# Reordering the per-head output normalisation against the convolution gating on the vector engine in the GLA mixer

A Trainium2 kernel in raw Bass, reviewed for correctness before it was run.

## The reference

~~~python
import jax, jax.numpy as jnp
from jax import lax
import numpy as np
D_MODEL = 1024
BATCH = 1
SEQ = 512
DEPTH = 1
N_MEM = 256
XATTN_HEADS = 4
XATTN_HEAD_DIM = D_MODEL // XATTN_HEADS
D_FF = 2816
GLA_HEADS = 4
GLA_DK = 64
GLA_DV = 128
GLA_KEY_W = GLA_HEADS * GLA_DK
GLA_VAL_W = GLA_HEADS * GLA_DV
GATE_RANK = 16
GATE_TAU = 16.0
CHUNK = 64
CONV_W = 512
CONV_K = 3
D_MIX = GLA_VAL_W + CONV_W
EPS = 1e-6
IN_SPLITS = (GLA_KEY_W, GLA_KEY_W, GLA_VAL_W, GLA_VAL_W, GATE_RANK, GATE_RANK,
             CONV_W, CONV_W, CONV_W)
D_IN = sum(IN_SPLITS)
def rms_norm(x, g):
    xf = x.astype(jnp.float32)
    y = xf * lax.rsqrt(jnp.mean(xf * xf, axis=-1, keepdims=True) + EPS)
    return (y * g.astype(jnp.float32)).astype(x.dtype)
def swiglu(h, w_gate, w_up, w_down):
    return (jax.nn.silu(h @ w_gate) * (h @ w_up)) @ w_down
def gla_chunked(q, k, v, g):
    b_, h_, s_, dk = q.shape
    dv = v.shape[-1]
    n = s_ // CHUNK
    q = q.reshape(b_, h_, n, CHUNK, dk)
    k = k.reshape(b_, h_, n, CHUNK, dk)
    v = v.reshape(b_, h_, n, CHUNK, dv)
    bcum = jnp.cumsum(g.reshape(b_, h_, n, CHUNK, dk), axis=3)
    b_last = bcum[:, :, :, -1:, :]
    q_in = q * jnp.exp(bcum)
    k_in = k * jnp.exp(-bcum)
    mask = jnp.tril(jnp.ones((CHUNK, CHUNK), dtype=bool))
    att = jnp.einsum('bhncd,bhnmd->bhncm', q_in, k_in)
    att = jnp.where(mask, att, 0.0)
    o_intra = jnp.einsum('bhncm,bhnmv->bhncv', att, v)
    k_st = k * jnp.exp(b_last - bcum)
    d_state = jnp.einsum('bhncd,bhncv->bhndv', k_st, v)
    decay = jnp.exp(b_last[:, :, :, 0, :])
    def step(state, inp):
        dec, ds = inp
        return dec[..., None] * state + ds, state
    init = jnp.zeros((b_, h_, dk, dv), jnp.float32)
    _, states = lax.scan(step, init, (jnp.moveaxis(decay, 2, 0), jnp.moveaxis(d_state, 2, 0)))
    states = jnp.moveaxis(states, 0, 2)
    o_inter = jnp.einsum('bhncd,bhndv->bhncv', q_in, states)
    return (o_intra + o_inter).reshape(b_, h_, s_, dv)
def low_rank_log_gate(z, w2, b2):
    zf = z.astype(jnp.float32) @ w2.astype(jnp.float32) + b2.astype(jnp.float32)
    lg = jax.nn.log_sigmoid(zf) / GATE_TAU
    bsz, s_ = z.shape[0], z.shape[1]
    return lg.reshape(bsz, s_, GLA_HEADS, GLA_DK).transpose(0, 2, 1, 3)
def to_heads(t, nh):
    bsz, s_, w = t.shape
    return t.reshape(bsz, s_, nh, w // nh).transpose(0, 2, 1, 3)
def token_mixing(h, w_in, gf_w, gf_b, gb_w, gb_b, gla_norm, conv_w, conv_b, w_out):
    bsz, s_, _ = h.shape
    proj = h @ w_in
    idx = np.cumsum(IN_SPLITS)[:-1].tolist()
    q, k, v, r, zf, zb, bg, cg, xv = jnp.split(proj, idx, axis=-1)
    qh = to_heads(q, GLA_HEADS).astype(jnp.float32) * (GLA_DK ** -0.5)
    kh = to_heads(k, GLA_HEADS).astype(jnp.float32)
    vh = to_heads(v, GLA_HEADS).astype(jnp.float32)
    g_fwd = low_rank_log_gate(zf, gf_w, gf_b)
    g_bwd = low_rank_log_gate(zb, gb_w, gb_b)
    o_fwd = gla_chunked(qh, kh, vh, g_fwd)
    flip = lambda t: jnp.flip(t, axis=2)
    o_bwd = flip(gla_chunked(flip(qh), flip(kh), flip(vh), flip(g_bwd)))
    o = o_fwd + o_bwd
    o = o * lax.rsqrt(jnp.mean(o * o, axis=-1, keepdims=True) + EPS)
    o = o * gla_norm.astype(jnp.float32).reshape(GLA_HEADS, 1, GLA_DV)
    o = o.transpose(0, 2, 1, 3).reshape(bsz, s_, GLA_VAL_W).astype(h.dtype)
    a_out = o * jax.nn.silu(r)
    u = cg * xv
    u_prev = jnp.pad(u[:, :-1], ((0, 0), (1, 0), (0, 0)))
    u_next = jnp.pad(u[:, 1:], ((0, 0), (0, 1), (0, 0)))
    conv = conv_w[0] * u_prev + conv_w[1] * u + conv_w[2] * u_next + conv_b
    c_out = bg * conv
    return jnp.concatenate([a_out, c_out], axis=-1) @ w_out
def memory_cross_attention(h, m, w_q, w_kv, w_o):
    q = to_heads(h @ w_q, XATTN_HEADS)
    kv = m @ w_kv
    k, v = jnp.split(kv, 2, axis=-1)
    k = to_heads(k, XATTN_HEADS)
    v = to_heads(v, XATTN_HEADS)
    s = jnp.einsum('bhsd,bhmd->bhsm', q.astype(jnp.float32), k.astype(jnp.float32))
    p = jax.nn.softmax(s * (XATTN_HEAD_DIM ** -0.5), axis=-1)
    o = jnp.einsum('bhsm,bhmd->bhsd', p, v.astype(jnp.float32)).astype(h.dtype)
    bsz, _, s_, _ = o.shape
    o = o.transpose(0, 2, 1, 3).reshape(bsz, s_, D_MODEL)
    return o @ w_o
def first_inputs(seed: int = 0) -> dict:
    key = jax.random.key(seed)
    ks = iter(jax.random.split(key, 40))
    def dense(shape, fan_in):
        return jax.random.normal(next(ks), shape, jnp.float32) * (fan_in ** -0.5)
    def gain(shape):
        return 1.0 + 0.02 * jax.random.normal(next(ks), shape, jnp.float32)
    def small(shape, scale=0.02, offset=0.0):
        return offset + scale * jax.random.normal(next(ks), shape, jnp.float32)
    L = DEPTH
    return {
        "x": jax.random.normal(next(ks), (BATCH, SEQ, D_MODEL), jnp.float32),
        "mem": jax.random.normal(next(ks), (BATCH, N_MEM, D_MODEL), jnp.float32),
        "ffn1_norm": gain((L, D_MODEL)),
        "ffn1_w_gate": dense((L, D_MODEL, D_FF), D_MODEL),
        "ffn1_w_up": dense((L, D_MODEL, D_FF), D_MODEL),
        "ffn1_w_down": dense((L, D_FF, D_MODEL), D_FF),
        "mix_norm": gain((L, D_MODEL)),
        "w_in": dense((L, D_MODEL, D_IN), D_MODEL),
        "gate_fwd_w": dense((L, GATE_RANK, GLA_KEY_W), GATE_RANK),
        "gate_fwd_b": small((L, GLA_KEY_W), 0.5, 1.0),
        "gate_bwd_w": dense((L, GATE_RANK, GLA_KEY_W), GATE_RANK),
        "gate_bwd_b": small((L, GLA_KEY_W), 0.5, 1.0),
        "gla_norm": gain((L, GLA_VAL_W)),
        "conv_w": dense((L, CONV_K, CONV_W), CONV_K),
        "conv_b": small((L, CONV_W)),
        "w_out": dense((L, D_MIX, D_MODEL), D_MIX),
        "xattn_norm": gain((L, D_MODEL)),
        "mem_norm": gain((L, D_MODEL)),
        "xattn_w_q": dense((L, D_MODEL, D_MODEL), D_MODEL),
        "xattn_w_kv": dense((L, D_MODEL, 2 * D_MODEL), D_MODEL),
        "xattn_w_o": dense((L, D_MODEL, D_MODEL), D_MODEL),
        "ffn2_norm": gain((L, D_MODEL)),
        "ffn2_w_gate": dense((L, D_MODEL, D_FF), D_MODEL),
        "ffn2_w_up": dense((L, D_MODEL, D_FF), D_MODEL),
        "ffn2_w_down": dense((L, D_FF, D_MODEL), D_FF),
        "final_norm": gain((D_MODEL,)),
    }
def first_block(x, mem, ffn1_norm, ffn1_w_gate, ffn1_w_up, ffn1_w_down, mix_norm, w_in,
              gate_fwd_w, gate_fwd_b, gate_bwd_w, gate_bwd_b, gla_norm, conv_w, conv_b,
              w_out, xattn_norm, mem_norm, xattn_w_q, xattn_w_kv, xattn_w_o,
              ffn2_norm, ffn2_w_gate, ffn2_w_up, ffn2_w_down, final_norm):
    for l in range(DEPTH):
        x = x + 0.5 * swiglu(rms_norm(x, ffn1_norm[l]), ffn1_w_gate[l], ffn1_w_up[l], ffn1_w_down[l])
        x = x + token_mixing(rms_norm(x, mix_norm[l]), w_in[l], gate_fwd_w[l], gate_fwd_b[l],
                             gate_bwd_w[l], gate_bwd_b[l], gla_norm[l], conv_w[l], conv_b[l], w_out[l])
        x = x + memory_cross_attention(rms_norm(x, xattn_norm[l]), rms_norm(mem, mem_norm[l]),
                                       xattn_w_q[l], xattn_w_kv[l], xattn_w_o[l])
        x = x + 0.5 * swiglu(rms_norm(x, ffn2_norm[l]), ffn2_w_gate[l], ffn2_w_up[l], ffn2_w_down[l])
    return rms_norm(x, final_norm)
DEPTH_2 = 2
N_MIXERS = 2
N_META = 16
N_HEADS = 16
QK_NOPE_DIM = 64
QK_ROPE_DIM = 32
QK_HEAD_DIM = QK_NOPE_DIM + QK_ROPE_DIM
V_HEAD_DIM = 64
Q_LORA_RANK = 384
KV_LORA_RANK = 256
ROPE_THETA = 10000.0
Q_BLOCK = 128
POOL_WINDOWS = (2, 4, 8, 16)
N_POOL_GROUPS = len(POOL_WINDOWS)
POOL_GROUP_DIM = D_MODEL // N_POOL_GROUPS
CONV_WIDTH = 3
NORM_EPS = 1e-6
N_MLA_LAYERS = len(range(0, DEPTH_2, N_MIXERS))
N_POOL_LAYERS = DEPTH_2 - N_MLA_LAYERS
def rmsnorm(x, g):
    xf = x.astype(jnp.float32)
    y = xf * lax.rsqrt(jnp.mean(xf * xf, axis=-1, keepdims=True) + NORM_EPS)
    return (y * g.astype(jnp.float32)).astype(x.dtype)
def rope_tables(length):
    inv = 1.0 / (ROPE_THETA ** (jnp.arange(0, QK_ROPE_DIM, 2, dtype=jnp.float32) / QK_ROPE_DIM))
    ang = jnp.arange(length, dtype=jnp.float32)[:, None] * inv[None, :]
    return jnp.cos(ang), jnp.sin(ang)
def apply_rope(x, cos, sin):
    xf = x.astype(jnp.float32)
    x1, x2 = jnp.split(xf, 2, axis=-1)
    c = cos[None, :, None, :]
    s = sin[None, :, None, :]
    return jnp.concatenate([x1 * c - x2 * s, x2 * c + x1 * s], axis=-1).astype(x.dtype)
def mla_mixer(h, w_dqkv, q_norm, w_uq, kv_norm, w_ukv, w_o, cos, sin):
    B, L, _ = h.shape
    a = h @ w_dqkv
    c_q, c_kv, k_rope = jnp.split(a, [Q_LORA_RANK, Q_LORA_RANK + KV_LORA_RANK], axis=-1)
    c_q = rmsnorm(c_q, q_norm)
    c_kv = rmsnorm(c_kv, kv_norm)
    q = (c_q @ w_uq).reshape(B, L, N_HEADS, QK_HEAD_DIM)
    q = jnp.concatenate([q[..., :QK_NOPE_DIM], apply_rope(q[..., QK_NOPE_DIM:], cos, sin)], axis=-1)
    kv = (c_kv @ w_ukv).reshape(B, L, N_HEADS, QK_NOPE_DIM + V_HEAD_DIM)
    k_nope, v = jnp.split(kv, [QK_NOPE_DIM], axis=-1)
    k_rope = apply_rope(k_rope[:, :, None, :], cos, sin)
    k = jnp.concatenate([k_nope, jnp.broadcast_to(k_rope, (B, L, N_HEADS, QK_ROPE_DIM))], axis=-1)
    scale = QK_HEAD_DIM ** -0.5
    outs = []
    for start in range(0, L, Q_BLOCK):
        end = start + Q_BLOCK
        qb = q[:, start:end]
        kb = k[:, :end]
        vb = v[:, :end]
        s = jnp.einsum('bqhd,bkhd->bhqk', qb, kb).astype(jnp.float32) * scale
        mask = jnp.arange(start, end)[:, None] >= jnp.arange(end)[None, :]
        s = jnp.where(mask[None, None], s, -jnp.inf)
        p = jax.nn.softmax(s, axis=-1).astype(vb.dtype)
        outs.append(jnp.einsum('bhqk,bkhd->bqhd', p, vb))
    o = jnp.concatenate(outs, axis=1).reshape(B, L, N_HEADS * V_HEAD_DIM)
    return o @ w_o
def pool_mixer(h, w_group, scale):
    B, L, D = h.shape
    hf = h.astype(jnp.float32).reshape(B, L, N_POOL_GROUPS, POOL_GROUP_DIM)
    csum = jnp.cumsum(hf, axis=1)
    t = jnp.arange(1, L + 1, dtype=jnp.float32)
    means = []
    for g, w in enumerate(POOL_WINDOWS):
        cg = csum[:, :, g, :]
        prev = jnp.pad(cg[:, :L - w], ((0, 0), (w, 0), (0, 0)))
        cnt = jnp.minimum(t, float(w))[None, :, None]
        means.append((cg - prev) / cnt)
    pooled = jnp.stack(means, axis=2)
    mixed = (pooled - hf).astype(h.dtype)
    y = jnp.einsum('blgc,gcd->blgd', mixed, w_group).reshape(B, L, D)
    return y * scale
def conv_ffn(h, w_up, conv_w, conv_b, w_down):
    L = h.shape[1]
    u = h @ w_up
    up = jnp.pad(u, ((0, 0), (CONV_WIDTH - 1, 0), (0, 0)))
    u = conv_b + sum(conv_w[j] * up[:, j:j + L] for j in range(CONV_WIDTH))
    gate, val = jnp.split(u, 2, axis=-1)
    return (jax.nn.silu(gate) * val) @ w_down
def second_inputs(seed: int = 0) -> dict:
    key = jax.random.key(seed)
    ks = jax.random.split(key, 24)
    f32 = jnp.float32
    def nrm(k, shape, fan_in):
        return jax.random.normal(k, shape, f32) * (fan_in ** -0.5)
    def gain(k, shape, s=0.05):
        return 1.0 + s * jax.random.normal(k, shape, f32)
    return {
        "x": jax.random.normal(ks[0], (BATCH, SEQ, D_MODEL), f32),
        "meta_tokens": jax.random.normal(ks[1], (N_META, D_MODEL), f32),
        "norm_mix_pre": gain(ks[2], (DEPTH_2, D_MODEL)),
        "norm_mix_post": gain(ks[3], (DEPTH_2, D_MODEL)),
        "norm_ffn_pre": gain(ks[4], (DEPTH_2, D_MODEL)),
        "norm_ffn_post": gain(ks[5], (DEPTH_2, D_MODEL)),
        "mla_w_dqkv": nrm(ks[6], (N_MLA_LAYERS, D_MODEL, Q_LORA_RANK + KV_LORA_RANK + QK_ROPE_DIM), D_MODEL),
        "mla_q_norm": gain(ks[7], (N_MLA_LAYERS, Q_LORA_RANK)),
        "mla_w_uq": nrm(ks[8], (N_MLA_LAYERS, Q_LORA_RANK, N_HEADS * QK_HEAD_DIM), Q_LORA_RANK),
        "mla_kv_norm": gain(ks[9], (N_MLA_LAYERS, KV_LORA_RANK)),
        "mla_w_ukv": nrm(ks[10], (N_MLA_LAYERS, KV_LORA_RANK, N_HEADS * (QK_NOPE_DIM + V_HEAD_DIM)), KV_LORA_RANK),
        "mla_w_o": nrm(ks[11], (N_MLA_LAYERS, N_HEADS * V_HEAD_DIM, D_MODEL), N_HEADS * V_HEAD_DIM),
        "pool_w_group": nrm(ks[12], (N_POOL_LAYERS, N_POOL_GROUPS, POOL_GROUP_DIM, POOL_GROUP_DIM), POOL_GROUP_DIM),
        "pool_scale": gain(ks[13], (N_POOL_LAYERS, D_MODEL), 0.1),
        "ffn_w_up": nrm(ks[14], (DEPTH_2, D_MODEL, 2 * D_FF), D_MODEL),
        "ffn_conv_w": nrm(ks[15], (DEPTH_2, CONV_WIDTH, 2 * D_FF), CONV_WIDTH),
        "ffn_conv_b": 0.01 * jax.random.normal(ks[16], (DEPTH_2, 2 * D_FF), f32),
        "ffn_w_down": nrm(ks[17], (DEPTH_2, D_FF, D_MODEL), D_FF),
    }
def second_block(x, meta_tokens, norm_mix_pre, norm_mix_post, norm_ffn_pre, norm_ffn_post,
              mla_w_dqkv, mla_q_norm, mla_w_uq, mla_kv_norm, mla_w_ukv, mla_w_o,
              pool_w_group, pool_scale, ffn_w_up, ffn_conv_w, ffn_conv_b, ffn_w_down):
    B, S, D = x.shape
    L = N_META + S
    L_pad = -(-L // Q_BLOCK) * Q_BLOCK
    meta = jnp.broadcast_to(meta_tokens.astype(x.dtype)[None], (B, N_META, D))
    h = jnp.concatenate([meta, x, jnp.zeros((B, L_pad - L, D), x.dtype)], axis=1)
    cos, sin = rope_tables(L_pad)
    for i in range(DEPTH_2):
        j = i // N_MIXERS
        a = rmsnorm(h, norm_mix_pre[i])
        if i % N_MIXERS == 0:
            m = mla_mixer(a, mla_w_dqkv[j], mla_q_norm[j], mla_w_uq[j], mla_kv_norm[j],
                          mla_w_ukv[j], mla_w_o[j], cos, sin)
        else:
            m = pool_mixer(a, pool_w_group[j], pool_scale[j])
        h = h + rmsnorm(m, norm_mix_post[i])
        f = conv_ffn(rmsnorm(h, norm_ffn_pre[i]), ffn_w_up[i], ffn_conv_w[i], ffn_conv_b[i], ffn_w_down[i])
        h = h + rmsnorm(f, norm_ffn_post[i])
    return h[:, N_META:L]
def setup_inputs(seed=0):
    out = dict(first_inputs(seed))
    for name, value in second_inputs(seed + 1).items():
        if name != "x":
            out[name + "_2"] = value
    return out
def reference(
    x, mem, ffn1_norm, ffn1_w_gate, ffn1_w_up, ffn1_w_down, mix_norm, w_in, gate_fwd_w,
    gate_fwd_b, gate_bwd_w, gate_bwd_b, gla_norm, conv_w, conv_b, w_out, xattn_norm, mem_norm,
    xattn_w_q, xattn_w_kv, xattn_w_o, ffn2_norm, ffn2_w_gate, ffn2_w_up, ffn2_w_down,
    final_norm, meta_tokens_2, norm_mix_pre_2, norm_mix_post_2, norm_ffn_pre_2, norm_ffn_post_2,
    mla_w_dqkv_2, mla_q_norm_2, mla_w_uq_2, mla_kv_norm_2, mla_w_ukv_2, mla_w_o_2,
    pool_w_group_2, pool_scale_2, ffn_w_up_2, ffn_conv_w_2, ffn_conv_b_2, ffn_w_down_2,
):
    x = first_block(
        x, mem, ffn1_norm, ffn1_w_gate, ffn1_w_up, ffn1_w_down, mix_norm, w_in, gate_fwd_w,
        gate_fwd_b, gate_bwd_w, gate_bwd_b, gla_norm, conv_w, conv_b, w_out, xattn_norm,
        mem_norm, xattn_w_q, xattn_w_kv, xattn_w_o, ffn2_norm, ffn2_w_gate, ffn2_w_up,
        ffn2_w_down, final_norm,
    )
    return second_block(
        x, meta_tokens_2, norm_mix_pre_2, norm_mix_post_2, norm_ffn_pre_2, norm_ffn_post_2,
        mla_w_dqkv_2, mla_q_norm_2, mla_w_uq_2, mla_kv_norm_2, mla_w_ukv_2, mla_w_o_2,
        pool_w_group_2, pool_scale_2, ffn_w_up_2, ffn_conv_w_2, ffn_conv_b_2, ffn_w_down_2,
    )
_drawn_inputs = setup_inputs
def setup_inputs(seed=0):
    import zlib
    import numpy as np
    out = dict(_drawn_inputs(seed))
    spreads = {}
    factors = {'ffn1_norm': 3.031,
     'gla_norm': 5.481,
     'conv_b': 3.444,
     'xattn_norm': 8.0,
     'mem_norm': 7.861,
     'ffn2_norm': 5.431,
     'ffn_conv_b_2': 5.291}
    for name, (base, spread) in spreads.items():
        noise = np.random.default_rng([zlib.crc32(name.encode()), seed]).standard_normal(out[name].shape)
        drawn = base * np.exp(spread * noise) if base else spread * noise
        out[name] = __import__('jax').numpy.asarray(drawn.astype(out[name].dtype))
    for name, factor in factors.items():
        out[name] = (out[name] * factor).astype(out[name].dtype)
    return out
~~~

## The kernel before

This version failed with a data race:

~~~text
RaceCondition: Single-core race (core 0)
WRITE(ms) without proper synchronization with prior op READ(ms) which is Activation instruction #434, but this WRITE is only synchronized with Activation instructions through #431.
Prior Instruction I-3709 : ACT Activation wait:S[dve_mix]>=31 out=[dt.float32@post_t_set+536:[[1608, 128], [1, 512]]] in=[dt.float32@ms_set:[[536, 128], [1, 512]], 0, 1, 0] func=ActivationFunctionType.Ln  update:S[act_step]++1
Current Instruction I-22266 : DVE TensorScalarPtr wait:S[pe_mix]>=17 out=[dt.float32@ms_set:[[536, 128], [1, 512]]] in=[dt.float32@PS1_set+512:[[1024, 128], [1, 512]], 0.0078125, 0.000001] op0=AluOpType.mult reverse0=False op1=AluOpType.add reverse1=False apply_transpose=False is_tensor_scalar_addr=False is_scalar_tensor_tensor=False is_tensor_tensor_scan=False negate_second_output=False  update:S[dve_mix]++1
~~~

Parts that the change does not touch are left out, as marked.

~~~python
from contextlib import ExitStack
import numpy as np
import concourse.bass as bass
from concourse import mybir
F32 = mybir.dt.float32
F32R = mybir.dt.float32r
U32 = mybir.dt.uint32
ALU = mybir.AluOpType
ACT = mybir.ActivationFunctionType
AX = mybir.AxisListType
P = 128
D = 1024
KD = D // P
S1 = 512
META = 16
S2 = S1 + META
ROW = 576
NEAR = META - 4
S3 = S2 - NEAR
LAST_AT = 64 - (META - NEAR)
CW = S2 // 2
QW = (NEAR + S3 // 2, S3 // 2)
KPAD = 5 * P
F = 2816
FT = F // P
PARTS = ((0, 8), (8, 8), (16, 6))
SEVEN_PARTS = ((0, 6), (6, 8), (14, 8))
EPS = 1e-6
MEM = 256
XH_HEADS, XHD = 4, 256
GH, GDK, GDV, CHUNK = 4, 64, 128, 64
NCH = S1 // CHUNK
MH, NOPE, ROPE, VD = 16, 64, 32, 64
QL, KVL = 384, 256
MLA_SCALE = float((NOPE + ROPE) ** -0.5)
WINDOWS = (2, 4, 8, 16)
RAW, SPLIT = 4, 2
SLOT = 8 * P
NEG = -float(2 ** 127)
LOG_EXP_SET = 6
C_ID, C_ONE, C_MF, C_MB, C_NEG, C_NEGM, C_DUP, C_ROPE, C_COR, C_RST = 0, 128, 256, 384, 512, 640, 656, 784, 1312, 1376
C_MINUS, C_QUARTER, C_END = 1888, 2016, 2144
GROUP_ROWS = (
# ... lines 44 to 121 left out
def program(nc, ctx, A, out):
    def sb(name, shape, dt=F32, scope=ctx):
        return scope.enter_context(nc.sbuf_tensor(name, shape, dt))
    def sem(name):
        return ctx.enter_context(nc.semaphore(name))
    sb("line_room", [P, 32])
    X = sb("X", [P, KD, S2])
    XHI = sb("XHI", [P, KD, ROW], F32R)
    XLO = sb("XLO", [P, KD, ROW], F32R)
# ... lines 131 to 163 left out
    M = sb("M", [P, KD, S2], scope=ffn_scope)
# ... lines 165 to 203 left out
    state = sb("state", [P, 4, NCH, GDV], scope=mix_c)
    att = sb("att", [P, 2, 2, S1], scope=mix_c)
    o_gla = sb("o_gla", [P, 2, S1], scope=mix_c)
    o_sq = sb("o_sq", [P, 2, S1], scope=mix_c)
# ... lines 208 to 289 left out
    NT = S1 // P
# ... lines 291 to 294 left out
    QA, QB = slice(0, QW[0]), slice(QW[0], S2)
    LIVE, LA = slice(NEAR, S2), slice(NEAR, QW[0])
    SQM = [flat(sq)[:, i * QW[0]:(i + 1) * QW[0]] for i in range(2)]
    ws_row = ws[:, :, :, :].rearrange("p a b s -> p (a b s)")
    SQA = [ws_row[:, i * QW[0]:(i + 1) * QW[0]] for i in range(KD - 1)] + [SQM[0]]
    SQC = [ws_row[:, i * S3:(i + 1) * S3] for i in range(4)]
    SQD = SQC + [flat(pa)[:, i * S3:(i + 1) * S3] for i in range(4)]
    SQB = [flat(sq)[:, 2 * QW[0]:2 * QW[0] + QW[1]], flat(sq)[:, 2 * QW[0] + QW[1]:2 * S2], acc[:, 0:QW[1]],
           acc[:, QW[1]:2 * QW[1]], fin_rn[:, 0:QW[1]]]
    PS = [ctx.enter_context(nc.psum_tensor(f"PS{i}", [P, 2, 512], F32)) for i in range(4)]
# ... lines 305 to 413 left out
    O_Q, O_K, O_V, O_R, O_Z = 0, 256, 512, 1024, 1536
    O_BG, O_CG, O_XV = 1568, 2080, 2592
# ... lines 416 to 431 left out
    HW = NOPE + ROPE
    mla_units = [straight(tiled(w_dqkv, KD, P * i, P), KD) for i in range(5)]
    mla_units += [straight(tiled(w_dqkv, KD, QL + KVL - NOPE, HW), KD, P, "rotary")]
    VH = 4
# ... lines 436 to 443 left out
    SEGS = []
    PHASE = {}
# ... lines 446 to 456 left out
    FLAT = []
# ... lines 458 to 463 left out
    NUNITS = len(FLAT)
    def raw_view(n, u):
        return raw[:, n % RAW, 0:u.kt * u.raw_cols].rearrange("p (k m) -> p k m", k=u.kt)
    O_OUT = PHASE["mla"] + 6 + 3 * MH // 4
    HELD = {O_OUT + 2 + i: (so_hi[:, i, :], so_lo[:, i, :]) for i in range(6)}
    HELD.update({PHASE["cffn0"] + i: (sc_hi[:, i, :], sc_lo[:, i, :]) for i in range(4)})
    MIX_HELD = PHASE["mix"] + 27
    HELD[MIX_HELD] = wo_hi[:, :], wo_lo[:, :]
    XAT_HELD = PHASE["xat"] + 3 * KD + 2
# ... lines 473 to 483 left out
    SEVENS = []
# ... lines 485 to 494 left out
    LAST = NUNITS - PARTS[-1][1]
# ... lines 496 to 562 left out
    LO_BY_POOL = {0: 1, 3: 2, 6: 3}
    LO_BY_DVE = {1: 1, 2: 2, 4: 3, 5: 4}
    SUM_OF = {1: 1, 2: 2, 4: 3, 5: 4}
# ... lines 566 to 600 left out
    SNAP = [post_t[:, i, 0:256] for i in range(3)]
    GATE_TILES = g_buf[:, 0:S1], g_conv[:, 0:S1]
    UP_TILES = u_buf[:, 0:S1], u_conv[:, 0:S1]
    HALF_A, HALF_B = slice(0, 256), slice(256, 512)
# ... lines 605 to 742 left out
    PE_SUMMED = (S_POOL, S_POOLP, S_CF1)
# ... lines 744 to 821 left out
    G_PRE = [gain_of("norm_mix_pre_2", i) for i in range(2)]
    G_POST = [gain_of("norm_mix_post_2", i) for i in range(2)]
    G_FPRE = [gain_of("norm_ffn_pre_2", i) for i in range(2)]
    G_FPOST = [gain_of("norm_ffn_post_2", i) for i in range(2)]
    GROUP_SIZES = [sum(r for _, _, r in group) for group in GROUP_ROWS]
# ... lines 827 to 837 left out
    ROW_LOADS = row_loads()
    ACT_ROWS = 10
    FIRST_HALVES = {0: (0, 0), 1: (1, 0), 3: (0, 1), 4: (1, 1)}
# ... lines 841 to 983 left out
    EARLY = 3
    PAIRED = 5
    NEXT = META - NEAR
    HELD_K = 2
# ... lines 988 to 1219 left out
    FORMS_AT = {(1, 0): (0,), (1, 1): (1,), (2, 0): (2,), (2, 1): (3,)}
# ... lines 1221 to 1537 left out
                    dve_rows_read(dve, n, pi, nt, n_down)
                else:
                    dve.wait_ge(lo_done, 2 * (LAST + 4))
                    dve_low(dve, LAST + 4, 0)
                    dve_low(dve, LAST + 4, 1)
            elif n == N_DOWN:
                dve_join(dve, link, n_down)
            elif n + KD in seven_of:
                down(0)
                down(1)
            else:
                run_loop(dve, 2, down)
            n_down = n
            n += KD
    def by_half(ap):
        return ap.rearrange("p (c w) -> p c w", c=2)
    def act_out(act):
        def square(t, c):
            dve_end.wait(act, ("f", t, c))
            cs = slice(c * 512, (c + 1) * 512)
            act_end.inc(nc.scalar.activation(f_sq[:, t % 2, cs], M_tok[:, t, cs], ACT.Square, accum_out=f_sum[:, t, c:c + 1]),
                        ("q", t, c))
        def root(t):
            dve_end.wait(act, ("ms", t))
            act_end.inc(act_rsqrt(act, sd[:, t:t + 1], ms[:, t:t + 1]), ("root", t))
        def x_rows(t, pair):
            turned.wait(act, ("x_out", t))
            act_end.inc(nc.scalar.activation(by_half(out_tok[:, t, :]), PS[pair][:, :, :], ACT.Copy), ("x_out", t))
        square(0, 0)
        square(0, 1)
        root(0)
        x_rows(0, tile_pair(0))
        square(1, 0)
        square(1, 1)
        root(1)
        x_rows(1, tile_pair(1))
        square(2, 0)
        square(2, 1)
        x_rows(2, tile_pair(0))
        root(2)
        square(3, 0)
        x_rows(3, tile_pair(2))
        square(3, 1)
        root(3)
    def dve_out(dve, link):
        def added(t, c):
            turned.wait(dve, ("f", t, c))
            if t == 0 and c == 0:
                dve.wait_ge(unit_read, PHASE["cffn1"] + 48)
                dve.wait_ge(gain_row_in, 16)
            cs = slice(c * 512, (c + 1) * 512)
            dve_end.inc(nc.vector.tensor_tensor(M_tok[:, t, cs], PS[tile_pair(t)][:, c, :], M_tok[:, t, cs], ALU.add), ("f", t, c))
            dve_end.wait(dve, ("f", t, c))
            dve_end.inc(nc.vector.tensor_tensor(f_gain[:, t % 2, cs], M_tok[:, t, cs], gain_row[:, cs], ALU.mult), ("g", t, c))
        def mean(t):
            act_end.wait(dve, ("q", t, 1))
            link(nc.vector.tensor_tensor(f_sum[:, t, 2:3], f_sum[:, t, 0:1], f_sum[:, t, 1:2], ALU.add))
            dve_end.inc(nc.vector.tensor_scalar(ms[:, t:t + 1], f_sum[:, t, 2:3], 1.0 / D, EPS, ALU.mult, ALU.add), ("ms", t))
        def scale(t):
            act_end.wait(dve, ("root", t))
            newton(link, rn[:, t:t + 1], ms[:, t:t + 1], rt[:, t:t + 1], sd[:, t:t + 1])
            act_end.wait(dve, ("x_out", t))
            dve_end.wait(dve, ("g", t, 1))
        def rows_out(t, c):
            cs = slice(c * 512, (c + 1) * 512)
            nc.vector.scalar_tensor_tensor(out_tok[:, t, cs], f_gain[:, t % 2, cs], rn[:, t:t + 1], out_tok[:, t, cs],
                                           ALU.mult, ALU.add).then_inc(out_ready, 1)
        added(0, 0)
        added(0, 1)
        added(1, 0)
        mean(0)
        scale(0)
        rows_out(0, 0)
        rows_out(0, 1)
        added(1, 1)
        added(2, 0)
        mean(1)
        scale(1)
        rows_out(1, 0)
        rows_out(1, 1)
        added(2, 1)
        added(3, 0)
        mean(2)
        scale(2)
        rows_out(2, 0)
        added(3, 1)
        mean(3)
        rows_out(2, 1)
        scale(3)
        rows_out(3, 0)
        rows_out(3, 1)
    pe_mix.declare("lg", *[("kt", i) for i in range(4)], *[("ds", i) for i in range(4)],
                   ("att", 0), ("att", 1), ("o", 0), ("o", 1), ("att", 2), ("att", 3),
                   ("osum", 0), ("osum", 1), ("o", 2), ("o", 3), ("osum", 2), ("osum", 3))
    act_mix.declare("gw", "abs", "exp", "ln", "eq", "es", "ek", *[("r", j) for j in range(4)], *[("ktc", i) for i in range(4)],
                    *[("tap", j) for j in range(4)],
                    ("osq", 0), ("osq", 1), ("osd", 0), ("osd", 1), ("osq", 2), ("osq", 3), ("osd", 2), ("osd", 3))
    dve_mix.declare("gz", "zl", *[("min", i) for i in range(4)], "scan", "diff", ("qin", 0), ("qin", 1), ("kst", 0), ("kst", 1),
                    ("kin", 0), ("kin", 1), ("state", 0), ("state", 1),
                    ("u", 0), ("u", 1), ("state", 2), ("u", 2), ("u", 3), ("state", 3),
                    "attz", ("att", 0), ("att", 1), ("c", 0), ("c", 1), ("att", 2), ("att", 3), ("c", 2),
                    ("oms", 0), ("oms", 1), ("oread", 0), ("y", 0), ("oread", 1), ("y", 1), ("c", 3), ("oms", 2),
                    ("oms", 3), ("oread", 2), ("y", 2), ("oread", 3), ("y", 3))
    W_OUT = 25
    THIRD_EARLY = 5
    SIDE = [PS[i][:, 1, :] for i in range(4)]
    MIXO_ORDER = [4, 5, 6, 7, 0, 1, 2, 3]
    def side_of(i, c):
        return SIDE[2 * (i % 2) + c % 2][:, c // 2 * GDV:(c // 2 + 1) * GDV]
    def pe_mixer(pe):
        n = PHASE["mix"]
        H, L = (lambda k: hi(k, 1)), (lambda k: lo(k, 1))
        def unit(j, ready=None, wait=True):
            pe_unit(pe, n + j, 0, FLAT[n + j], H, L, outs_of((n + j) % 4, 1), ready, wait=wait)
        unit(0, lambda k: pe.wait_ge(x_lo, KD * D_MIX + k + 1))
        pr_ = (n + 3) % 4
        pe.wait_ge(unit_read, n)
        pe_norm(pe, S_MIX, pr_, 1)
        for t in range(4):
            ins = nc.tensor.matmul(PS[pr_][:, 1, t:t + 1], acc[:, t * P:(t + 1) * P], ones[:, 0:1], start=True, stop=True)
        ins.then_inc(norm_sum, 1)
        unit(1)
        unit(2)
        pe.wait_ge(norm_ms, S_MIX + 1)
        pe.wait_ge(unit_read, n + 1)
        act_mix.wait(pe, "gw")
        dve_mix.wait(pe, "zl")
        for i in range(4):
            ins = nc.tensor.matmul(SIDE[i], gate_w[:, i * P:(i + 1) * P], zz[:, :], start=True, stop=True)
        pe_mix.inc(ins, "lg")
        unit(3)
        unit(4)
        act_mix.wait(pe, "abs")
        dve_mix.wait(pe, ("min", 3))
        for i in range(4):
            m = n + 5 + i
            s = m % SPLIT
            for kk in range(2):
                pe.wait_ge(lo_done, 2 * m + kk + 1)
                k = 2 * i + kk
                wh, wl = w_hi[:, s, kk * 512:(kk + 1) * 512], w_lo[:, s, kk * 512:(kk + 1) * 512]
                for t in range(4):
                    xh, xl = H(k)[:, t * P:(t + 1) * P], L(k)[:, t * P:(t + 1) * P]
                    nc.tensor.matmul(SIDE[t], xh, wh, start=(k == 0), stop=False)
                    nc.tensor.matmul(SIDE[t], xh, wl, start=False, stop=False)
                    ins = nc.tensor.matmul(SIDE[t], xl, wh, start=False, stop=(k == KD - 1))
            ins.then_inc(unit_summed, 1)
        pe.wait_ge(unit_read, n + 5)
        for j in range(4):
            unit(9 + j, wait=False)
        pe.wait_ge(unit_read, n + 9)
        dve_mix.wait(pe, ("kst", 1))
        for i in range(4):
            for t in range(4):
                ins = nc.tensor.transpose(SIDE[i][:, t * P:(t + 1) * P], t3[:, i, t * P:(t + 1) * P], ident)
            pe_mix.inc(ins, ("kt", i))
        for j in range(4):
            for jj in range(2 if j < 4 else 0):
                unit(13 + 2 * j + jj)
            if j == 0:
                act_mix.wait(pe, ("ktc", 3))
            elif j >= 2:
                dve_mix.wait(pe, ("state", j - 2))
            for c in (range(0, NCH - 1) if j < 2 else range(1, NCH)):
                p0 = CHUNK * (c % 2)
                for a in range(2):
                    v0 = (j % 2) * 2 * GDV + a * GDV
                    ins = nc.tensor.matmul(side_of(j, c)[GDK * a:GDK * (a + 1), :],
                                           kst_tok[p0:p0 + CHUNK, j, c // 2, GDK * a:GDK * (a + 1)],
                                           v_tok[p0:p0 + CHUNK, c // 2, v0:v0 + GDV], start=True, stop=True)
            pe_mix.inc(ins, ("ds", j))
        dve_mix.wait(pe, ("kin", 1))
        def scores(pair):
            for h in pair:
                if h < 2:
                    dve_mix.wait(pe, ("state", 2 + h))
                else:
                    dve_mix.wait(pe, ("att", h - 2))
            for d in range(2):
                for t in range(4):
                    for h in pair:
                        i, p0 = 2 * d + h // 2, GDK * (h % 2)
                        ins = nc.tensor.matmul(SIDE[2 * (h % 2) + d][:, t * P:(t + 1) * P], k_in[p0:p0 + GDK, i, t * P:(t + 1) * P],
                                               q_in[p0:p0 + GDK, i, t * P:(t + 1) * P], start=True, stop=True)
                        if d == 1 and t == 3:
                            pe_mix.inc(ins, ("att", h))
        def tiles(j, ks):
            pe_unit(pe, n + j, 0, FLAT[n + j], H, L, outs_of((n + j) % 4, 1), wait=ks[0] == 0, signal=ks[-1] == KD - 1, ks=ks)
        def out_first(at):
            m = n + W_OUT
            if at == 0:
                dve_mix.wait(pe, ("oread", 0))
                pe.wait_ge(unit_read, m - 3)
                pe.wait_ge(lo_done, 2 * (m + 1))
            pe.wait_ge(x_lo, KD * D_MIXO + at + 1)
            pe_out_tile(pe, m, H, L, 1, at)
        def outputs(pair):
            banks = [PS[(n + 21 + h) % 4][:, 0, :] for h in pair]
            for h, bank in zip(pair, banks):
                pe.wait_ge(unit_read, n + 22 + h)
                dve_mix.wait(pe, ("att", h))
                for t in range(4):
                    nc.tensor.matmul(bank[:, t * P:(t + 1) * P], v_tok[:, t, h * GDV:(h + 1) * GDV],
# ... lines 1741 to 1751 left out
        def output_norm(h):
            act_mix.wait(pe, ("osq", h))
            dve_mix.wait(pe, ("att", 2 if h < 2 else 3))
            pe_mix.inc(nc.tensor.matmul(SIDE[h], ones, osq[h], start=True, stop=True), ("osum", h))
        unit(21)
# ... lines 1757 to 1770 left out
        m = n + W_OUT
        dve_mix.wait(pe, ("oread", 1))
        pe.wait_ge(unit_read, m - 2)
        pe.wait_ge(lo_done, 2 * (m + 2))
        for at in range(KD):
            if at == KD - 1:
                dve_mix.wait(pe, ("oread", 2))
                pe.wait_ge(unit_read, m - 1)
                pe.wait_ge(lo_done, 2 * (MIX_HELD + 1))
# ... lines 1780 to 1786 left out
        pe.wait_ge(mem_loaded, 16)
        dve_mix.wait(pe, ("oms", 3))
        for j in range(2, KD):
            m = n + W_OUT + j
            if j == 3:
                dve_mix.wait(pe, ("oread", j))
            for k in memory_tiles(j):
                pe_memory(pe, k)
# ... lines 1795 to 1853 left out
    OMS = [ms[:, 0:S1], ms[:, 0:S1], att[:, 0, 0, :], att[:, 1, 0, :]]
    OSD = [sd[:, 0:S1], sd[:, 0:S1], att[:, 0, 1, :], att[:, 1, 1, :]]
    def act_mixer(act):
# ... lines 1857 to 1907 left out
        def root(h):
            dve_mix.wait(act, ("oms", h))
            act_mix.inc(act_rsqrt(act, OSD[h], OMS[h]), ("osd", h))
        def split(h):
# ... lines 1912 to 1954 left out
    def dve_mixer(dve, link):
        n = PHASE["mix"]
        R = rn[:, 0:S1]
# ... lines 1958 to 2002 left out
        act_mix.wait(dve, "es")
        dve_mix.wait(dve, ("qin", 1))
        for d in range(2):
            dve_mix.inc(nc.vector.tensor_tensor(t3[:, 2 * d:2 * d + 2, :], ks[:, :, :], t2[:, 2 * d:2 * d + 2, :], ALU.mult),
                        ("kst", d))
        act_mix.wait(dve, "ek")
        for d in range(2):
            dve_mix.inc(nc.vector.tensor_tensor(k_in[:, 2 * d:2 * d + 2, :], ks[:, :, :], t1[:, 2 * d:2 * d + 2, :], ALU.mult),
                        ("kin", d))
        dve.wait_ge(unit_summed, n + 9)
        for t in range(4):
            nc.vector.tensor_scalar(v_tok[:, t, :], SIDE[t], rn[:, S1 + t:S1 + t + 1], None, ALU.mult).then_inc(unit_read, 1)
        for j in range(4):
            if j >= 2:
                act_mix.wait(dve, ("r", j - 2))
            nc.vector.tensor_tensor(mtmp[:, j % 2, :], summed(9 + j), R, ALU.mult).then_inc(unit_read, 1)
        def states(i):
            pe_mix.wait(dve, ("ds", i))
            order = range(0, NCH - 1) if i < 2 else range(NCH - 1, 0, -1)
            step = 1 if i < 2 else -1
            for at, c in enumerate(order):
                ds, to = side_of(i, c), state[:, i, c + step, :]
                if at == 0:
                    ins = nc.vector.tensor_copy(to, ds)
                else:
                    ins = nc.vector.scalar_tensor_tensor(to, state[:, i, c, :], dec[:, i, c:c + 1], ds, ALU.mult, ALU.add)
                if at == NCH - 2:
                    dve_mix.inc(ins, ("state", i))
                else:
                    link(ins)
        for j in range(4):
            nc.vector.tensor_tensor(cv[:, j, :], summed(13 + j), R, ALU.mult).then_inc(unit_read, 1)
            if j == 1:
                states(0)
        states(1)
        act_mix.wait(dve, ("r", 3))
        for j in range(4):
            if j >= 2:
                dve_mix.wait(dve, ("u", j - 2))
            nc.vector.tensor_tensor(mtmp[:, j % 2, :], summed(17 + j), R, ALU.mult).then_inc(unit_read, 1)
            dve.wait_ge(unit_read, n + 18 + j)
            dve_mix.inc(nc.vector.tensor_tensor(cu[:, j, 1:S1 + 1], mtmp[:, j % 2, :], cv[:, j, :], ALU.mult), ("u", j))
            if j == 1:
                states(2)
        states(3)
        def side_taps(j):
            act_mix.wait(dve, ("tap", j))
            link(nc.vector.scalar_tensor_tensor(cv[:, j, :], cu[:, j, 0:S1], column("conv_w", (0, 0), j), cv[:, j, :],
                                                ALU.mult, ALU.add))
            link(nc.vector.scalar_tensor_tensor(cv[:, j, :], cu[:, j, 2:S1 + 2], column("conv_w", (0, 2), j), cv[:, j, :],
                                                ALU.mult, ALU.add))
        def gated(j):
            if j >= 2:
                dve_mix.wait(dve, ("c", j - 2))
            nc.vector.tensor_tensor(mtmp[:, j % 2, :], summed(21 + j), R, ALU.mult).then_inc(unit_read, 1)
        def convolved(j):
            dve.wait_ge(unit_read, n + 22 + j)
            dve_mix.inc(nc.vector.tensor_tensor(cv[:, j, :], mtmp[:, j % 2, :], cv[:, j, :], ALU.mult), ("c", j))
        pe_mix.wait(dve, ("kt", 3))
        dve_mix.inc(nc.vector.memset(att[:, :, :, :], 0.0), "attz")
        dve_mix.wait(dve, "attz")
        def masked(h):
            pe_mix.wait(dve, ("att", h))
            for d in range(2):
                mask = const[:, (C_MF, C_MB)[d]:(C_MF, C_MB)[d] + P].bitcast(U32)
                link(nc.vector.copy_predicated(att[:, h % 2, d, :].rearrange("p (t w) -> p t w", w=P),
                                               mask.rearrange("p (o w) -> p o w", o=1).to_broadcast([P, 4, P]),
                                               SIDE[2 * (h % 2) + d].rearrange("p (t w) -> p t w", w=P)))
            if h >= 2:
                pe_mix.wait(dve, ("o", h - 2))
            dve_mix.inc(nc.vector.tensor_tensor(att_sum[:, h % 2, :], att[:, h % 2, 0, :], att[:, h % 2, 1, :], ALU.add), ("att", h))
        def lower(h):
            src = o_gla[:, h % 2, :] if h < 4 else cv[:, h - 4, :]
            dve.wait_ge(x_hi, KD * D_MIXO + MIXO_ORDER.index(h) + 1)
            nc.vector.tensor_tensor(lo(h, 1), src, hi(h, 1).bitcast(F32), ALU.subtract).then_inc(x_lo, 1)
        def mean(h):
            pe_mix.wait(dve, ("osum", h))
            dve_mix.inc(nc.vector.tensor_scalar(OMS[h], SIDE[h], 1.0 / GDV, EPS, ALU.mult, ALU.add), ("oms", h))
        def normed(h):
            act_mix.wait(dve, ("osd", h))
            newton(link, OSD[h], OMS[h], rt[:, 0:S1], OSD[h])
            if h >= 2:
                dve.wait_ge(x_lo, KD * D_MIXO + MIXO_ORDER.index(h - 2) + 1)
            dve_mix.inc(nc.vector.scalar_tensor_tensor(o_gla[:, h % 2, :], PS[(n + 21 + h) % 4][:, 0, :],
                                                       column("gla_norm", 0, h), OSD[h], ALU.mult, ALU.mult), ("oread", h))
            dve_mix.wait(dve, ("oread", h))
            dve_mix.inc(nc.vector.tensor_tensor(o_gla[:, h % 2, :], o_gla[:, h % 2, :], r_act[:, h, :], ALU.mult), ("y", h))
        gated(0)
        masked(0)
        masked(1)
        gated(1)
        side_taps(0)
        side_taps(1)
        convolved(0)
        convolved(1)
        side_taps(2)
        side_taps(3)
        masked(2)
        masked(3)
        gated(2)
        convolved(2)
        mean(0)
        mean(1)
        normed(0)
        gated(3)
        normed(1)
        lower(4)
        convolved(3)
        lower(5)
        lower(6)
        lower(7)
        lower(0)
        lower(1)
        mean(2)
        mean(3)
        normed(2)
        lower(2)
        normed(3)
        lower(3)
        dve_out_units(dve, n + W_OUT, S_XAT, beside=lambda m: dve_memory(dve, link, m))
    VALUES_AT = {5: 0, 9: 1, 12: 2, 16: 3}
    pe_x.declare(*[("mt", k) for k in range(KD)], "msum",
                 *[y for x in range(12) for y in ([("t", x - 1)] if x else []) + [("s", x)]
                   + ([("pv", VALUES_AT[x], dt) for dt in range(2)] if x in VALUES_AT else [])],
                 ("s", 12), ("t", 11), ("s", 13), ("t", 12), ("s", 14), ("pv", 2, 0), ("pv", 2, 1), ("t", 13), ("s", 15),
                 ("t", 14), ("t", 15), ("pv", 3, 0), ("pv", 3, 1))
    act_x.declare(*[(a, k) for k in range(KD) for a in ("mhi", "msq")], "msd",
                  *[("vh", hf, t) for hf in range(2) for t in range(2)],
                  *[y for x in range(12) for y in ([("tc", x - 1)] if x else []) + [("p", x)]],
                  ("p", 12), ("tc", 11), ("p", 13), ("tc", 12), ("p", 14), ("tc", 13), ("p", 15), ("tc", 14), ("tc", 15))
    dve_x.declare(*[(a, k) for k in range(KD) for a in ("mlo", "macc")], "mms", "mrn",
                  *[y for i in range(11) for y in [("max", i)] + ([("tl", i - 1)] if i else []) + [("pn", i)]],
                  ("max", 11), ("tl", 10), ("max", 12), ("pn", 11), ("max", 13), ("tl", 11), ("pn", 12), ("max", 14), ("tl", 12),
                  ("pn", 13), ("pn", 14), ("max", 15), ("tl", 13), ("pn", 15), ("tl", 14), ("tl", 15))
    XS = [PS[0][:, 0, 0:MEM], PS[0][:, 1, 0:MEM]]
    XT = PS[1][:, 1, 0:MEM]
    XQ = [PS[1 + j % 3][:, 0, :] for j in range(KD)]
    XV = [PS[2][:, 1, :], PS[3][:, 1, :]]
    def pe_xat(pe):
        n = PHASE["xat"]
        H, L = (lambda k: hi(k, 1)), (lambda k: lo(k, 1))
        MHI, MLO = (lambda k: m_hi[:, k, :]), (lambda k: m_lo[:, k, :])
        for j in range(KD):
            pe_unit(pe, n + j, 0, FLAT[n + j], MHI, MLO, [(PS[(n + j) % 4][:, 0, 0:MEM], 0, MEM)],
                    (lambda k: dve_x.wait(pe, ("mlo", k))) if j == 0 else None)
        dve_x.wait(pe, "mrn")
        for j in range(KD):
            m = n + KD + j
            s, hf = m % SPLIT, j // 4
            for kk in range(2):
                pe.wait_ge(lo_done, 2 * m + kk + 1)
                k = 2 * (j % 4) + kk
                wh, wl = w_hi[:, s, kk * 512:(kk + 1) * 512], w_lo[:, s, kk * 512:(kk + 1) * 512]
                for t in range(2):
                    xh, xl = m_hi[:, k, t * P:(t + 1) * P], m_lo[:, k, t * P:(t + 1) * P]
                    nc.tensor.matmul(SIDE[2 * hf + t], xh, wh, start=(k == 0), stop=False)
                    nc.tensor.matmul(SIDE[2 * hf + t], xh, wl, start=False, stop=False)
                    ins = nc.tensor.matmul(SIDE[2 * hf + t], xl, wh, start=False, stop=(k == KD - 1))
            ins.then_inc(unit_summed, 1)
        n += 2 * KD
        pe.wait_ge(unit_read, n - KD)
        def score(i):
            h, t = i // 4, i % 4
            pe.wait_ge(unit_read, n + 2 * h + 2)
            if i >= 2:
                act_x.wait(pe, ("p", i - 2))
            for kk in range(2):
                ins = nc.tensor.matmul(XS[i % 2], xq[:, 2 * h + kk, t * P:(t + 1) * P], xk[:, 2 * h + kk, :],
                                       start=(kk == 0), stop=(kk == 1))
            pe_x.inc(ins, ("s", i))
        def turn(i):
            dve_x.wait(pe, ("pn", i))
            if i:
                dve_x.wait(pe, ("tl", i - 1))
            for mt in range(2):
                ins = nc.tensor.transpose(XT[:, mt * P:(mt + 1) * P], xp[:, i % 3, mt * P:(mt + 1) * P], ident)
            pe_x.inc(ins, ("t", i))
        def values(h):
            dve_x.wait(pe, ("tl", 4 * h + 3))
            if h:
                pe.wait_ge(x_lo, KD * D_XATO + 2 * h)
            for dt in range(2):
                for mt in range(2):
                    own = slice(h * XHD + dt * P, h * XHD + (dt + 1) * P)
                    vh, vl = xv_hi[:, mt, own], xv_lo[:, mt, own]
                    ph, pl = xpt_hi[:, h % 2, mt, :], xpt_lo[:, h % 2, mt, :]
                    nc.tensor.matmul(XV[dt], vh, ph, start=(mt == 0), stop=False)
                    nc.tensor.matmul(XV[dt], vh, pl, start=False, stop=False)
                    ins = nc.tensor.matmul(XV[dt], vl, ph, start=False, stop=(mt == 1))
                pe_x.inc(ins, ("pv", h, dt))
        def beside(x):
            if x == 0:
                pe.wait_ge(norm_ms, S_XAT + 1)
            else:
                turn(x - 1)
            score(x)
            if x in VALUES_AT:
                values(VALUES_AT[x])
        def query(j):
            def ready(k):
                if j == 0:
                    pe.wait_ge(x_lo, KD * D_XAT + k + 1)
                if j >= 2 and k == KD // 2:
                    beside(2 * (j - 2))
# ... lines 2207 to 2421 left out
    FIN_X_AT = {14: 0, 24: 1, 34: 2, 44: 3, 54: 4, 64: 5, 70: 6, 74: 7}
# ... lines 2423 to 2429 left out
    ITEMS = (4, 2, 1, 3, 0)
    KEYS = {j: META + P * j for j in range(5)}
    QROW = {j: max(META + P * (j - 1), 0) for j in range(5)}
    OFF = {}
    for j in ITEMS:
        OFF[j] = sum((i + 1) * P for i in ITEMS[:ITEMS.index(j)])
    WIDE = PS[0][:, :, :].rearrange("p b c -> p (b c)")
    TURN = PS[2][:, :, :].rearrange("p b c -> p (b c)")
    PLACE = {4: WIDE[:, 0:528], 2: WIDE[:, 528:800], 1: WIDE[:, 800:944], 3: PS[1][:, 0, 0:400], 0: PS[1][:, 0, 400:416]}
    GROUPS = ((4, 2, 1), (3, 0))
    NI = len(ITEMS)
    PAIRS = MH // 2
    SEQ = [(2 * p + a, j) for p in range(PAIRS) for j in ITEMS for a in range(2)]
# ... lines 2443 to 2452 left out
    FIRST_JOBS = q_jobs(0) + kv_jobs(0)
    LAST_SLOTS = (0, 1, 2, 3)
    JOB_SLOTS = (0, 1, 2, 3, 4, 5, 6, 7, 8, 9, 10, 11, 14, 16, 18)
    PRE_JOBS, N_AHEAD = q_jobs(1), 2
    JOB_AT = {x: [] for x in range(len(SEQ))}
# ... lines 2458 to 2464 left out
    JOBS = FIRST_JOBS + PRE_JOBS[:N_AHEAD] + [job for x in range(len(SEQ)) for job in JOB_AT[x]]
    job_summed.declare(*[(j.kind, j.at) for j in JOBS if not j.last])
    job_read.declare(*[(j.kind, j.at) for j in JOBS if not j.last])
    JOB_BANKS = [(2, 0), (2, 1), (0, 0), (0, 1), (1, 0), (1, 1), (2, 0), (2, 1), (3, 0), (3, 1), (1, 1),
                 (3, 0), (3, 1), (1, 1), (3, 0)]
    LATE_BANK, VALUE_BANK = (1, 1), (3, 1)
    KEY_BANK = 8
# ... lines 2472 to 2488 left out
    SCORES_AT = {4: (2, 0), 6: (2, 1), 7: (3, 0), 9: (3, 1)}
# ... lines 2490 to 2504 left out
    PROBS_AT = {0: ((1, 1),), 1: ((1, 3),), 2: ((1, 0),), 5: ((2, 4),), 6: ((2, 2), (2, 1)), 7: ((2, 3),),
                8: ((2, 0), (3, 4)), 9: ((3, 2),)}
    PROBS_FIRST = ((0, 4), (0, 2), (0, 1), (0, 3), (0, 0), (1, 4))
# ... lines 2508 to 2524 left out
    MAXIMA_AT = {0: (1, 1), 5: (2, 0), 7: (2, 1), 8: (3, 0)}
# ... lines 2526 to 2531 left out
    SCALED_AT = {6: ((2, 4), (2, 2)), 7: ((2, 1),), 8: ((2, 3),), 9: ((2, 0), (3, 4)), 0: ((1, 2),), 1: ((1, 1),),
# ... lines 2533 to 2646 left out
    SUM_PAIR = 2
# ... lines 2648 to 2676 left out
    EARLY_OUT = {x: (j, ks) for x, j, ks in (
# ... lines 2678 to 2782 left out
    HI_AT = {5: 4, 9: 5}
    HELD_AT = {73: 2, 74: 3, 76: 4, 77: 5, 79: 6}
    A_HALF, B_HALF = slice(0, CW), slice(CW, S2)
    SQ_B = [sq[:, 0, A_HALF], sq[:, 1, A_HALF], sq[:, 0, B_HALF], sq[:, 1, B_HALF], g_act[:, A_HALF], g_act[:, B_HALF],
# ... lines 2787 to 2909 left out
    def dve_mla(dve, link):
        n = PHASE["mla"]
        R = rn[:, 0:S2]
# ... lines 2913 to 2993 left out
    ACC_B_AT = {0: (1,), 2: (2,), 4: (3,), 6: (4,), 8: (5,), 9: (6,)}
    def dve_mla_out(dve, link):
        def acc_b(s, m, src):
# ... lines 2997 to 2999 left out
            else:
                dve.wait_ge(acc_done, KD * s + m)
                nc.vector.tensor_tensor(acc[:, B_HALF], acc[:, B_HALF], src, ALU.add).then_inc(acc_done, 1)
        def mean(half, c):
            return nc.vector.tensor_scalar(ms[:, half], PS[SUM_PAIR][:, c, 0:CW], 1.0 / D, EPS, ALU.mult, ALU.add)
        def root(half):
# ... lines 3006 to 3014 left out
        pe_h.wait(dve, "sa")
        dve_h.inc(mean(A_HALF, 0), "msa")
        act_h.wait(dve, "sda")
        root(A_HALF)
# ... lines 3019 to 3039 left out
        dve.wait_ge(norm_sum, len([x for x in range(S_MLAP + 1) if x not in PE_SUMMED]))
        mean(B_HALF, 1).then_inc(norm_ms, 1)
        pe_h.wait(dve, "sha")
        dve_h.inc(mean(A_HALF, 0), "msha")
        dve.wait_ge(norm_sd, S_MLAP + 1)
        root(B_HALF)
# ... lines 3046 to 3062 left out
        dve.wait_ge(norm_sum, len([x for x in range(S_CF0 + 1) if x not in PE_SUMMED]))
        mean(B_HALF, 1).then_inc(norm_ms, 1)
        dve.wait_ge(norm_sd, S_CF0 + 1)
        root(B_HALF)
# ... lines 3067 to 3089 left out
    ALL = range(KD)
    PRODUCTS = range(2 * KD)
    MIXED = 4
# ... lines 3093 to 3106 left out
    SPARE, BETWEEN, BEHIND = 7, 4, 2
    PRODUCT_BANKS = [(3, 0), (2, 0), (3, 1), (2, 1), (0, 1), (0, 0)]
# ... lines 3109 to 3434 left out
    def dve_join(dve, link, n_down):
# ... lines 3436 to 3448 left out
        def acc_a(j):
# ... lines 3450 to 3455 left out
            dve_q.inc(ins, ("aa", j))
        def mean(q, src):
            return nc.vector.tensor_scalar(ms[:, q], src, 1.0 / D, EPS, ALU.mult, ALU.add)
        def root(q):
# ... lines 3460 to 3496 left out
        def halved(c):
# ... lines 3498 to 3503 left out
            else:
                link(ins)
        def normed(g):
            for m in (2 * g, 2 * g + 1):
                evicted(dve, m)
# ... lines 3509 to 3541 left out
        pe_q.wait(dve, "sa")
        dve_q.inc(mean(QA, bank(3, 0)), "msa")
        act_q.wait(dve, "sda")
        root(QA)
# ... lines 3546 to 3567 left out
        dve.wait_ge(norm_sum, len([x for x in range(S_CF0P + 1) if x not in PE_SUMMED]))
        mean(QB, PS[0][:, 0, 0:QW[1]]).then_inc(norm_ms, 1)
        post_a(8)
        link(nc.vector.memset(pa[:, 0:4, 0:16], 0.0))
        dve.wait_ge(norm_sd, S_CF0P + 1)
        root(QB)
        for k in range(KD + 2):
            post_b(1, k, QB, G_FPOST[0], low_b)
            if k == 8:
                pe_q.wait(dve, ("sx", KD - 1))
                dve_q.inc(mean(QA, bank(1, 0)), "mspa")
        dve.wait_ge(acc_done, KD * (S_POOL + 1))
        mean(QB, bank(1, 1)).then_inc(norm_ms, 1)
        act_q.wait(dve, "sdpa")
        root(QA)
# ... lines 3583 to 3586 left out
        for g, win in enumerate(WINDOWS):
            if g == 0:
                continue
            if g == 2:
                dve.wait_ge(unit_summed, N_POOL + 4)
                link(nc.vector.memset(pa[:, 4:8, 0:16], 0.0))
            normed(g)
            pooled(g, win)
        half_a, half_b = (PS[3][:, c, 0:S3 // 2] for c in range(2))
# ... lines 3596 to 3598 left out
        pe_q.wait(dve, "last_sum")
        dve_q.inc(mean(LA, half_a), "msppa")
        dve.wait_ge(acc_done, KD * (S_POOLP + 1))
        mean(QB, half_b).then_inc(norm_ms, 1)
        dve_low(dve, N_CF1 + 1, 0)
        act_q.wait(dve, "sdppa")
# ... lines 3605 to 3717 left out
INPUTS = ("x", "mem", "ffn1_norm", "ffn1_w_gate", "ffn1_w_up", "ffn1_w_down", "mix_norm", "w_in", "gate_fwd_w", "gate_fwd_b",
# ... lines 3719 to 3723 left out
def kernel(**inputs):
# ... lines 3725 to 3728 left out
    for name in INPUTS + ("const",):
        a = constant_tile() if name == "const" else np.ascontiguousarray(inputs[name])
        arrays["in_" + name] = a
        views[name] = nc.dram_tensor("in_" + name, a.shape, mybir.dt.from_np(a.dtype), kind="ExternalInput").ap()
    out = nc.dram_tensor("out_0", (1, S1, D), F32, kind="ExternalOutput").ap()
# ... lines 3734 to 3737 left out
~~~

## The change

The four GLA heads' outputs are normalised by a mean square on the vector engine, a reciprocal root on the scalar engine and a Newton refinement back on the vector engine. Heads 0 and 1 share `ms` and `sd`, so head 1's mean must wait until head 0 has finished with both. The change puts `mean(1)` behind `normed(0)`. It also moves `mean(0)` ahead of `convolved(2)`, so that the scalar engine computes head 0's root while the vector engine does the convolution product. The `dve_mix.declare` list follows the new order.

~~~diff
--- before.py
+++ after.py
@@ -1634,10 +1634,10 @@
                     ("osq", 0), ("osq", 1), ("osd", 0), ("osd", 1), ("osq", 2), ("osq", 3), ("osd", 2), ("osd", 3))
     dve_mix.declare("gz", "zl", *[("min", i) for i in range(4)], "scan", "diff", ("qin", 0), ("qin", 1), ("kst", 0), ("kst", 1),
                     ("kin", 0), ("kin", 1), ("state", 0), ("state", 1),
                     ("u", 0), ("u", 1), ("state", 2), ("u", 2), ("u", 3), ("state", 3),
-                    "attz", ("att", 0), ("att", 1), ("c", 0), ("c", 1), ("att", 2), ("att", 3), ("c", 2),
-                    ("oms", 0), ("oms", 1), ("oread", 0), ("y", 0), ("oread", 1), ("y", 1), ("c", 3), ("oms", 2),
+                    "attz", ("att", 0), ("att", 1), ("c", 0), ("c", 1), ("att", 2), ("att", 3), ("oms", 0), ("c", 2),
+                    ("oread", 0), ("y", 0), ("oms", 1), ("oread", 1), ("y", 1), ("c", 3), ("oms", 2),
                     ("oms", 3), ("oread", 2), ("y", 2), ("oread", 3), ("y", 3))
     W_OUT = 25
     THIRD_EARLY = 5
     SIDE = [PS[i][:, 1, :] for i in range(4)]
@@ -2099,12 +2099,12 @@
         side_taps(3)
         masked(2)
         masked(3)
         gated(2)
+        mean(0)
         convolved(2)
-        mean(0)
+        normed(0)
         mean(1)
-        normed(0)
         gated(3)
         normed(1)
         lower(4)
         convolved(3)
~~~

## The check

The check is the build for the chip, then a run in the instruction-level simulator with its race detector on. The run must end, and the outputs must be finite and agree with the reference within bounds. The ways it can end:

A. it passes
B. a data race: two accesses to the same memory (SBUF, PSUM or DRAM) that nothing orders, a PSUM bank conflict among them
C. a semaphore race: a wait that different increments can meet, or an increment or clear that is not ordered with a wait and can change what the wait sees
D. deadlock or hang: instructions wait on each other for ever, whether the build finds the cycle, the simulator stops, or the run times out
E. NaN or inf turns up in an output or on the way
F. wrong values: finite, but they differ from the reference by more than the check allows
G. a read of memory that was never written or still holds another tile's data, or an access out of bounds
H. the build refuses the kernel: no space, an operand or instruction that the hardware rules do not allow, or a check of the builder such as low-precision accumulation
I. the chip stops the program with an error

## The review, before the run

**The reported race on `ms`.** `OMS = [ms[:, 0:S1], ms[:, 0:S1], ...]`, so `mean(1)` overwrites what `root(0)` reads. `mean(1)` now follows `normed(0)`, which opens with `act_mix.wait(dve, ("osd", h))`. That event is raised by the last instruction of `act_rsqrt`, behind the Ln, so the Ln's read is ordered before the write. The vector engine's own reads of `ms` in `newton` go through `link`, and `dve_mix.wait(dve, ("oread", h))` follows. Closed.

**`sd`, the twin hazard.** `OSD[0]` and `OSD[1]` are both `sd[:, 0:S1]`. In the old order `root(1)` could write `sd` during head 0's Newton step. `root(1)` waits for `("oms", 1)`, now counted after `("oread", 0)` and `("y", 0)`, so every head 0 use of `sd` is finished. Closed.

**Counts on `dve_mix`.** Up to `("att", 3)` there are 29 events. The new list gives `oms 0`=30, `c 2`=31, `oread 0`=32, `y 0`=33, `oms 1`=34, `oread 1`=35, `y 1`=36, `c 3`=37. The code runs `mean(0)`, `convolved(2)`, `normed(0)` (two increments), `mean(1)`, `gated(3)` (no `dve_mix` increment), `normed(1)` (two), `convolved(3)`. These match one for one. The old count of 31 for `oms 0` agrees with the race report.

**Waits that lost an implied meaning.** `("oread", 0)` no longer implies `("oms", 1)`. PE takes `("oread", 0)` in `out_first`, which by the visible unit banking should write bank column 0, while `mean(1)` reads `SIDE[1]`, column 1. The main output loop waits for `("oread", 1)`, and the visible later stage waits for `("oms", 3)`. `("oms", 0)` no longer implies `("c", 2)`. `root(0)` touches `ms`, `post_t` and `sd`, while `convolved(2)` touches `mtmp` and `cv`.

**Deadlock.** `mean(0)` needs `osum 0`, hence `osq 0`, before `c 2` is raised. That would hang only if the scalar engine waited for `c 2`, to split tile 6, ahead of `osq 0`. That part of its stream is hidden. The report shows the vector engine synchronised through #431 and the Ln at #434. The former is probably `osq 1`, reached through `osum 1`. Two instructions between them would fit the splits of tiles 4 and 5, though other work is possible. `o 0` is also ready before `masked(2)`, so waiting for `c 2` first would make little sense. Then `normed(0)` needs only `osd 0`, declared before `osd 1`. `mean(1)` needs `osum 1`, which needs `osq 1`. `gated(3)` still precedes `outputs` for head 3, which waits for `unit_read`. No cycle is visible.

**Heads 2 and 3.** Their means and roots live in four separate slices of `att`. `masked(2)` and `masked(3)` have finished with those slices, because `output_norm` waits for `("att", 3)` before `osum 2` and `osum 3`. The scratch `post_t` is shared between `root(0)` and `root(1)`. `root(1)` is ordered behind `root(0)`'s Exp through `oms 1`. `root(3)` waits for `oms 3`, which does not imply `osd 2`. If both use the same row, a write-after-read on the in-order scalar engine remains, and it is untouched by this change.

**`mtmp`, `cv`, `o_gla`.** `gated(3)` still waits for `("c", 1)`. `convolved(2)` still waits for its own `unit_read`. `lower(4)` and later are unchanged, and `normed(2)` still waits on `x_lo` before reusing `o_gla[:, 0]`.

**PSUM.** `SIDE[0]` and `SIDE[1]` are separate banks, each read after its own `osum` event. By the Trainium skill's PSUM page two engines in one bank and quadrant at once collide, and no such pair is added here.

**Numerics and shapes.** Operands and formulas are identical; only the order moves. No new allocation and no new uninitialised read.

**Least trusted.** The hidden scalar-engine order around `osq`, `split` and `root`, then everything after this point in the program, which the previous run did not get through.

A 68%, B 15%, C 1%, D 6%, E 2%, F 5%, G 1%, H 1%, I 1%.

Forecast: A

## The result

The version passed the check. It also gave the right result on a Trainium2 chip.

## Why

**What failed before.** The earlier report names the pair. The reader is an `ActivationFunctionType.Ln` on `ms`, waiting for `dve_mix` at 31. The writer is a vector instruction that reads `PS1_set+512`, multiplies by 0.0078125, adds 0.000001, and waits for `pe_mix` at 17.

Counting the old declare list, 31 is `("oms", 0)`. Counting `pe_mix`, 17 is `("osum", 1)`. So the writer was `mean(1)` and the reader the Ln of `root(0)`. Both use the same bytes, because `OMS` begins `[ms[:, 0:S1], ms[:, 0:S1], ...`. `mean(1)` waited for PE only, and nothing tied it to head 0's root.

**What orders `ms` now.** On the vector engine `mean(1)` stands behind `normed(0)`. That function opens with `act_mix.wait(dve, ("osd", h))`, and `root` raises the event on what `act_rsqrt` returns. Its body is left out, but the Ln in the report updates `act_step`, so a later instruction presumably carries the event. On the vector engine `newton` is given `link` for its own reads of `ms` (its body is left out), and `dve_mix.wait(dve, ("oread", h))` follows before `mean(1)`. The Trainium skill's page "VectorE: DVE Perf Modes" says program order alone does not make a same-engine read-after-write safe, so explicit waits inside the Newton chain matter too.

**`sd`.** `OSD[0]` and `OSD[1]` share `sd[:, 0:S1]`. `root(1)` waits for `("oms", 1)`, which is now raised after `oread 0` and `y 0`. Head 0's last use of `sd` is therefore over. In the old order `root(1)` could have overwritten `sd` under head 0's Newton step. The detector reported `ms`, so that second pair was never shown.

**Counts.** The new list gives `oms 0` 30, `c 2` 31, `oread 0` 32, `y 0` 33, `oms 1` 34, `oread 1` 35, `y 1` 36, `c 3` 37. The code raises them in that order. Had the calls moved while the list stayed old, `c 2` would stand for 30, the count that `mean(0)` raises. A wait for it could then pass before `cv[:, 2, :]` is written, unless the event helper checks order. Not run.

**No cycle.** In vector order the calls are `mean(0)`, `convolved(2)`, `normed(0)`, `mean(1)`, `gated(3)`, `normed(1)`. In scalar order the declared events are `osq 0`, `osq 1`, `osd 0`, `osd 1`. `normed(0)` waits for `osd 0`, which needs `oms 0`, raised earlier, and whatever stands before it on the scalar engine, part of which is left out. `root(1)` waits for `oms 1`, whose producer `mean(1)` waits for `osum 1`, and that needs `osq 1`, which precedes both roots.

Two slips nearby would hang (not run). With `mean(1)` behind `normed(1)`, the vector engine would wait for `osd 1` while its own later instruction held `oms 1`. With `mean(2)` ahead of `gated(3)`, PE would stop before `o 3` for `unit_read`, while `mean(2)` waited for `osum 2`, declared after `o 3`.

**Waits that became weaker.** `("oread", 0)` no longer covers `mean(1)`. PE takes it in `out_first`, and `mean(1)` reads `SIDE[1]`, column 1 of `PS[1]`. Each 512-column fp32 row of a `PS` tensor fills one PSUM bank. The pass shows nothing collided there. The later `("oread", 1)` still covers `oms 1`.

**Not settled.** No run separates moving `mean(1)` back from moving `mean(0)` forward. The first repairs the reported race. The second looks like a matter of overlap only, and no timing is shown.

## On a chip

A simulator pass leaves open whether the chip's own Ln and root arithmetic stay inside the bounds: the Trainium skill's page "ScalarE: Activation LUTs" says activation results are not fp32-exact, and nothing shown says how the simulator models them. For this version the stated chip run gave the right result, which closes it for those inputs.

## The review in hindsight

The forecast was right. The deciding step was "`mean(1)` now follows `normed(0)`, which opens with `act_mix.wait(dve, ("osd", h))`", joined to the twin check on `sd`. The review looked past the reported buffer and showed that one move closes both hazards.

The recount of `dve_mix` was the second support: 29 events to `("att", 3)`, then eight matched one for one, with the old `oms 0` at 31 confirmed by the wait in the race report. It also listed waits that lost an implied meaning, which is where a reorder of counted events can do harm.

Its main doubt, whether the scalar engine takes `c 2` before `osq 0`, could not be closed from the visible lines, and it was marked as such. The guess that #431 is `osq 1` stays unproven, but the result did not depend on it.

The Newton scratch `rt` was not named. It is shared by both heads, yet in the lines shown only the vector engine uses it, and `normed(1)` follows `normed(0)` there, behind the wait for `("oread", 0)`.

## What to carry to other kernels

When two loop trips share one scratch slice, place the next trip's first write behind the wait that proves the previous trip's last reader on the other engine is done, and check the companion buffers of the same trip as well. When events are counted on one semaphore, a moved instruction changes what the counts between its old and its new place imply. Recount the list against the code, then go through each waiter that relied on the old order.
